# A change to a kernel

A Trainium2 kernel in Tile. Each change is traced through the code before it is run; then its result is given, and at the end why.

## The inputs

From the reference program:

~~~python
D_MODEL = 2048
BATCH = 1
SEQ = 1024
DEPTH = 1
D_MIX = D_MODEL
RWKV_W = D_MIX // 2
HGRN_W = D_MIX - RWKV_W
RWKV_HEAD = 64
RWKV_HEADS = RWKV_W // RWKV_HEAD
HGRN_EXPAND = 128
HGRN_HEADS = HGRN_W // HGRN_EXPAND
HGRN_DV = HGRN_W // HGRN_HEADS
DECAY_LORA = 96
A_LORA = 96
CHUNK = 64
NORM_EPS = 1e-6
LNX_EPS = 64e-5
N_RWKV_COLS = 4 * RWKV_W + DECAY_LORA + A_LORA
N_HGRN_COLS = 4 * HGRN_W
N_IN = N_RWKV_COLS + N_HGRN_COLS
kernel_name = "hymba_rwkv7_hgrn2_layer"
_first_inputs = setup_inputs
_narrow_inputs = setup_inputs
_drawn_inputs = setup_inputs
def setup_inputs(seed: int = 0) -> dict:
    key = jax.random.key(seed)
    ks = jax.random.split(key, 20)
    f32 = jnp.float32
    nrm = lambda k, s, sc: (jax.random.normal(k, s, f32) * sc)
    return {
        "x": nrm(ks[0], (BATCH, SEQ, D_MODEL), 1.0),
        "norm_g": 1.0 + nrm(ks[1], (DEPTH, D_MODEL), 0.02),
        "w_in": nrm(ks[2], (DEPTH, D_MODEL, N_IN), D_MODEL ** -0.5),
        "mu": jax.random.uniform(ks[3], (DEPTH, N_RWKV_COLS), f32, 0.0, 1.0),
        "w0": jax.random.uniform(ks[4], (DEPTH, RWKV_W), f32, -4.0, 0.0),
        "w2": nrm(ks[5], (DEPTH, DECAY_LORA, RWKV_W), 0.1),
        "a0": nrm(ks[6], (DEPTH, RWKV_W), 0.1),
        "a2": nrm(ks[7], (DEPTH, A_LORA, RWKV_W), 0.1),
        "k_k": 0.85 + nrm(ks[8], (DEPTH, RWKV_W), 0.02),
        "k_a": 1.0 + nrm(ks[9], (DEPTH, RWKV_W), 0.02),
        "r_k": nrm(ks[10], (DEPTH, RWKV_HEADS, RWKV_HEAD), 0.1),
        "lnx_w": 1.0 + nrm(ks[11], (DEPTH, RWKV_W), 0.02),
        "lnx_b": nrm(ks[12], (DEPTH, RWKV_W), 0.01),
        "hgrn_norm_g": 1.0 + nrm(ks[13], (DEPTH, HGRN_W), 0.02),
        "lb_param": nrm(ks[14], (DEPTH + 1, HGRN_W), 0.1),
        "w_out": nrm(ks[15], (DEPTH, D_MIX, D_MODEL), D_MIX ** -0.5),
        "final_g": 1.0 + nrm(ks[16], (D_MODEL,), 0.02),
    }
def setup_inputs(seed=0):
    import zlib
    import numpy as np
    out = dict(_first_inputs(seed))
    spreads = {}
    factors = {'a0': 4.554,
     'k_k': 8.0,
     'k_a': 8.0,
     'lnx_w': 8.0,
     'lnx_b': 8.0,
     'hgrn_norm_g': 7.459,
     'final_g': 2.899}
    for name, (base, spread) in spreads.items():
        noise = np.random.default_rng([zlib.crc32(name.encode()), seed]).standard_normal(out[name].shape)
        drawn = base * np.exp(spread * noise) if base else spread * noise
        out[name] = __import__('jax').numpy.asarray(drawn.astype(out[name].dtype))
    for name, factor in factors.items():
        out[name] = (out[name] * factor).astype(out[name].dtype)
    return out
def setup_inputs(seed=0):
    out = dict(_narrow_inputs(seed))
    wider = {'k_k': 11.39,
     'k_a': 3.76,
     'lnx_w': 5.09,
     'lnx_b': 10.34,
     'hgrn_norm_g': 4.25,
     'final_g': 3.26}
    for name, times in wider.items():
        mean = out[name].mean()
        out[name] = (mean + times * (out[name] - mean)).astype(out[name].dtype)
    return out
def setup_inputs(seed=0):
    import zlib
    import numpy as np
    out = dict(_drawn_inputs(seed))
    spreads = {}
    factors = {}
    for name, (base, spread) in spreads.items():
        noise = np.random.default_rng([zlib.crc32(name.encode()), seed]).standard_normal(out[name].shape)
        drawn = base * np.exp(spread * noise) if base else spread * noise
        out[name] = __import__('jax').numpy.asarray(drawn.astype(out[name].dtype))
    for name, factor in factors.items():
        out[name] = (out[name] * factor).astype(out[name].dtype)
    return out
~~~

## The kernel

This version passes the check below. Parts that the changes do not touch are left out, as marked.

~~~python
import math
from functools import partial
from contextlib import ExitStack
import numpy as np
import concourse.bass as bass
import concourse.tile as tile
from concourse import mybir
F32 = mybir.dt.float32
F32R = mybir.dt.float32r
U8 = mybir.dt.uint8
AF = mybir.ActivationFunctionType
ALU = mybir.AluOpType
AX = mybir.AxisListType
P = 128
T = 1024
D = 2048
W = 1024
HT = 512
NK = D // P
NP = 8
LORA = 96
KS = 8
C0 = math.exp(-0.5)
NORM_EPS = 1e-6
LNX_EPS = 64e-5
# ... lines 26 to 31 left out
CID, CBU, CPB, CPK, CBO, CO2, CRS, CIQ, NCST = 0, 128, 256, 512, 768, 896, 898, 1410, 1666
LEVELS = (1, 2, 4, 8, 16, 32)
def shape_constants():
    c = np.zeros((P, NCST), np.float32)
    p = np.arange(P)
    c[:, CID : CID + P] = np.eye(P)
    hs, ss = (p // 32) % 2, 32 * (p // 64) + p % 32
    c[:, CBU : CBU + P] = hs[:, None] == (p // 64)[None, :]
    t = np.arange(64)
    for base, s in ((CPB, ss), (CPK, p % 64)):
        le = s[:, None] <= t[None, :]
        lt = s[:, None] < t[None, :]
        c[:, base : base + 256] = np.concatenate([le, lt, lt, le], axis=1)
    c[:, CBO : CBO + P] = (p // 64)[:, None] == (p // 64)[None, :]
    c[:, CO2 : CO2 + 2] = (p // 64)[:, None] == np.arange(2)[None, :]
    c[:, CRS : CRS + HT] = (np.arange(HT) % 64 != 0)[None, :]
    q = p // 32
    iq = np.arange(8)[None, :, None] + 8 * q[:, None, None] == np.arange(32)[None, None, :]
    c[:, CIQ : CIQ + 256] = iq.reshape(P, 256)
    m = np.zeros((P, P + 64 * len(LEVELS)), np.float32)
    m[:, :P] = np.eye(P)
    u = np.arange(64)
    for l, b in enumerate(LEVELS):
        lo = 2 * b * (u // b)
        m[:, P + 64 * l : P + 64 * (l + 1)] = (p[:, None] >= lo) & (p[:, None] < lo + b)
    return c, m
class Layer:
    def __init__(self, ctx, tc):
        self.tc, self.nc = tc, tc.nc
        self.sq = self.nc.sync
        self.cp = ctx.enter_context(tc.tile_pool(name="const", bufs=1))
        self.ps = ctx.enter_context(tc.tile_pool(name="ps", bufs=1, space=bass.MemoryType.PSUM))
        self.dr = ctx.enter_context(tc.tile_pool(name="dr", bufs=1, space=bass.MemoryType.DRAM))
    def constants(self, cst, msk, vecs):
        nc, cp = self.nc, self.cp
        self.cst = cp.tile([P, CIQ], F32, name="cst")
        self.csrc = cst
        self.msk = cp.tile([P, P + 64 * len(LEVELS)], U8, name="msk")
        self.vec = cp.tile([P, NVEC], F32, name="vec")
# ... lines 71 to 73 left out
        self.ident = self.cst[:, CID : CID + P]
        self.mhalf = cp.tile([P, 8], F32, name="mhalf")
        nc.vector.memset(self.mhalf, -0.5)
        v = self.vec
        self.omu = cp.tile([P, 34], F32, name="omu")
        nc.vector.tensor_scalar(self.omu[:, 0:32], v[:, VMU : VMU + 32], -1.0, 1.0, op0=ALU.mult, op1=ALU.add)
        nc.vector.tensor_scalar(self.omu[:, 32:34], v[:, VMWD : VMWD + 2], -1.0, 1.0, op0=ALU.mult, op1=ALU.add)
        self.hw0 = cp.tile([P, NP], F32, name="hw0")
        self.ha0 = cp.tile([P, NP], F32, name="ha0")
        self.hka = cp.tile([P, NP], F32, name="hka")
        self.oka = cp.tile([P, NP], F32, name="oka")
        self.hhn = cp.tile([P, NP], F32, name="hhn")
# ... lines 86 to 89 left out
        mx = cp.tile([P, NP], F32, name="lbmx")
        e = cp.tile([P, 2, NP], F32, name="lbe")
# ... lines 92 to 97 left out
        lb = cp.tile([P, NP], F32, name="lb")
        nc.vector.tensor_tensor(lb, e[:, 0, :], mx, op=ALU.mult)
        self.fm = cp.tile([P, NP], F32, name="fm")
        self.fc = cp.tile([P, NP], F32, name="fc")
        nc.vector.tensor_scalar(self.fm, lb, -0.5, 0.5, op0=ALU.mult, op1=ALU.add)
        nc.vector.tensor_tensor(self.fc, lb, self.fm, op=ALU.add)
    def scan_state(self, ctx):
        nc = self.nc
        self.sp = ctx.enter_context(self.tc.tile_pool(name="scan", bufs=1))
        sp = self.sp
        mf = sp.tile([P, P + 64 * len(LEVELS)], F32, name="mf", tag="PB")
        nc.sync.dma_start(out=mf, in_=self.msrc)
        nc.gpsimd.tensor_copy(self.msk, mf)
        self.rstate = [self.dr.tile([P, P], F32, name=f"rstate{i}") for i in range(NP)]
        self.hstate = [self.dr.tile([P, P], F32, name=f"hstate{i}") for i in range(NP)]
        self.carry = sp.tile([P, 34], F32, name="carry")
        self.AT = sp.tile([P, 4, P], F32, name="AT")
        self.Ep = sp.tile([P, 8, 65], F32, name="Ep")
        self.Bb = sp.tile([P, 8, P], F32, name="Bb")
        self.Kb = sp.tile([P, 8, P], F32, name="Kb")
        self.Vt = sp.tile([P, 8, P], F32, name="Vt")
        self.TT = sp.tile([P, 8, P], F32, name="TT")
        self.Pb = sp.tile([64, 8, 64], F32, name="Pb")
        self.Xh = sp.tile([64, 8, 64], F32, name="Xh")
        for t in (self.AT, self.Bb, self.Kb, self.Vt, self.TT, self.Pb, self.Xh):
            nc.gpsimd.memset(t, 0.0)
        nc.gpsimd.memset(self.Ep[:, :, 0:1], 1.0)
    def psum(self, tag, bufs):
        return self.ps.tile([P, 512], F32, name=tag, tag=tag, bufs=bufs)
    def pg(self):
        return self.psum("g", 2)
    def pm(self):
        return self.psum("m", 3)
    def pc(self):
        return self.psum("c", 3)
    def tmp(self, name, bufs=1, n=HT, parts=P, tag=None):
        return self.sp.tile([parts, n], F32, name=name, tag=tag or name, bufs=bufs)
    def col_tile(self, name):
        return self.ap.tile([P, HT + 1], F32, name=name, tag="a", bufs=AB)
    def shifted(self, dst, ps, col, mu, half, rows=P):
        nc = self.nc
        s = self.col_tile("shift")
        nc.scalar.activation(s[:rows, 1:], ps[:rows, :], AF.Copy, scale=mu[:rows])
        if half == 0:
            nc.gpsimd.memset(s[:rows, 0:1], 0.0)
            nc.gpsimd.tensor_copy(self.carry[:rows, col : col + 1], s[:rows, HT : HT + 1])
        else:
            nc.gpsimd.tensor_copy(s[:rows, 0:1], self.carry[:rows, col : col + 1])
        nc.vector.scalar_tensor_tensor(
            dst, ps[:rows, :], self.omu[:rows, col : col + 1], s[:rows, 0:HT], op0=ALU.mult, op1=ALU.add
        )
    def rwkv_evac(self, which, i, half, ps):
        nc = self.nc
        mu = self.vec[:, VMU + 8 * which + i : VMU + 8 * which + i + 1]
        t = self.col_tile(("r_", "k_", "v_", "g_")[which])[:, 0:HT]
        self.shifted(t, ps, 8 * which + i, mu, half)
        if which == 3:
            th = self.tmp("th", 2)
            nc.scalar.activation(th, t, AF.Tanh, scale=0.5)
            nc.vector.scalar_tensor_tensor(t, th, 1.0, t, op0=ALU.add, op1=ALU.mult)
        return t
    def hgrn_evac(self, which, i, ps):
# ... lines 160 to 170 left out
        if which == 1:
            q = self.sp.tile([P, 4, 192], F32, name="hq", tag="hq")
# ... lines 173 to 179 left out
        nc.scalar.activation(th, ps, AF.Tanh, scale=0.5)
        g = self.tmp("hg")
        nc.vector.scalar_tensor_tensor(g, th, 1.0, ps, op0=ALU.add, op1=ALU.mult)
        return g
    def hgrn_scan(self, i, half, f, k, q, v, g, y):
        nc, ident = self.nc, self.ident
        nch = 4
        cs = [slice(c * P, (c + 1) * P) for c in range(nch)]
        pt = self.pm()
# ... lines 189 to 199 left out
        AT = self.AT
# ... lines 201 to 215 left out
        for l in range(1, 8):
# ... lines 217 to 228 left out
            nt = self.sp.tile([P, n], F32, name=f"tot{b}")
# ... lines 230 to 265 left out
        st = self.sp.tile([P, 5, P], F32, name="hst")
# ... lines 267 to 283 left out
        ss = self.tmp("hss", 1, 8)
        sq = self.tmp("th", 2)
# ... lines 286 to 293 left out
        on = self.tmp("on", tag="hv")
# ... lines 295 to 298 left out
        pt = self.pm()
# ... lines 300 to 303 left out
        self.sq.dma_start(out=y, in_=yt)
    def rwkv_scan(self, i, half, r, k, v, g, thwd, adm, w2, a2, lsc, xsc, y):
        nc, sp, ident, cst = self.nc, self.sp, self.ident, self.cst
        Ep, Bb, Kb, Vt, TT = self.Ep, self.Bb, self.Kb, self.Vt, self.TT
        col = slice(i * P, (i + 1) * P)
        one = lambda tile_, off=0: tile_[:, off + i : off + i + 1]
        ch = lambda x: x.rearrange("p (c t) -> p c t", t=64)
        wa = sp.tile([LORA, 2, P], F32, name="wa")
        self.sq.dma_start(out=wa[:, 0, :], in_=w2[:, col])
        self.sq.dma_start(out=wa[:, 1, :], in_=a2[:, col])
        S = sp.tile([P, P], F32, name="S")
        if half == 0:
            nc.gpsimd.memset(S, 0.0)
        else:
            self.sq.dma_start(out=S, in_=self.rstate[i])
        kk = self.tmp("kk")
        nc.scalar.activation(kk, k, AF.Copy, scale=one(self.vec, VKK))
        ksq = self.tmp("ksq")
# ... lines 322 to 328 left out
        nc.scalar.activation(thw, pz, AF.Tanh, scale=0.5, bias=one(self.hw0))
        nc.vector.tensor_scalar_add(thw, thw, 1.0)
        G = self.tmp("G", tag="km")
        nc.vector.tensor_tensor_scan(G, cst[:, CRS : CRS + HT], thw, initial=0.0, op0=ALU.mult, op1=ALU.add)
        nc.scalar.activation(Ep[:, :, 1:65], ch(G), AF.Exp, scale=-0.5 * C0)
        Em = self.tmp("Em")
        nc.scalar.activation(Em, G, AF.Exp, scale=0.5 * C0)
# ... lines 336 to 339 left out
        nc.scalar.activation(tha, pz, AF.Tanh, scale=0.5, bias=one(self.ha0))
        yield
        pn = self.pm()
        for c in range(8):
            nc.tensor.matmul(
                pn[0:64, 2 * c : 2 * c + 2], lhsT=ksq[:, 64 * c : 64 * c + 64], rhs=cst[:, CO2 : CO2 + 2],
                start=True, stop=True,
            )
        D2 = self.tmp("D2", 1, 8)
        for b in (0, 1):
            for h in (0, 1):
                nc.vector.tensor_scalar(
                    D2[64 * b + 32 * h : 64 * b + 32 * h + 32, :],
                    pn[32 * b : 32 * b + 32, h : 16 : 2],
                    1e-24, -2.0, op0=ALU.max, op1=ALU.mult,
                )
        nc.vector.reciprocal(D2, D2)
        yield
        AR = sp.tile([P, 4, 4, 64], F32, name="AR")
        par = lambda x: x.rearrange("p (j e t) -> p j e t", e=2, t=64)
        Ev = Ep.rearrange("p (j e) t -> p j e t", e=2)
        nc.vector.tensor_tensor(AR[:, :, 1:3, :], par(kk), Ev[:, :, :, 0:64], op=ALU.mult)
        yield
        km = self.tmp("km")
        nc.vector.tensor_scalar(km, tha, one(self.hka), one(self.oka), op0=ALU.mult, op1=ALU.add)
        nc.vector.tensor_tensor(km, km, k, op=ALU.mult)
        yield
        ab = k
        nc.vector.scalar_tensor_tensor(ab, tha, 1.0, kk, op0=ALU.add, op1=ALU.mult)
        yield
        for h in (0, 1):
            hp = slice(64 * h, 64 * h + 64)
            nc.vector.tensor_tensor(
                Bb.rearrange("p c (b h t) -> p c b h t", b=2, h=2)[hp, :, :, h, :],
                ab.rearrange("p (c b t) -> p c b t", b=2, t=32)[hp],
                Em.rearrange("p (c b t) -> p c b t", b=2, t=32)[hp],
                op=ALU.mult,
            )
            yield
        nc.vector.tensor_tensor(AR[:, :, 0:4:3, :], par(r), Ev[:, :, :, 1:65], op=ALU.mult)
        yield
        PB = sp.tile([P, 8, P], F32, name="PB")
        PBv = PB.rearrange("p (j e) t -> p j (e t)", e=2)
        for _ in range(PW):
            yield
        for q in (0, 1):
            yield
            pp = self.pm()
            for c in range(4 * q, 4 * q + 4):
                nc.tensor.matmul(
                    pp[:, (c % 4) * P : (c % 4 + 1) * P], lhsT=Bb[:, c, :],
                    rhs=AR[:, c // 2, 2 * (c % 2) : 2 * (c % 2) + 2, :], start=True, stop=True,
                )
            for c in range(4 * q, 4 * q + 4):
                nc.vector.scalar_tensor_tensor(
                    PB[:, c, :], pp[:, (c % 4) * P : (c % 4 + 1) * P], D2[:, c : c + 1],
                    cst[:, CPB + (c % 2) * P : CPB + (c % 2 + 1) * P], op0=ALU.mult, op1=ALU.mult,
                )
        yield
        q_ = self.sq
        for b in (0, 1):
            for h in (0, 1):
                rows = slice(64 * b + 32 * h, 64 * b + 32 * h + 32)
                for e in (0, 1):
                    q_.dma_start(
                        out=lsc[b, e::2, h, :, :].rearrange("j s t -> s j t"),
                        in_=PBv[rows, :, 64 + 64 * e + 32 * b : 96 + 64 * e + 32 * b],
                    )
        L = sp.tile([P, 32, 32], F32, name="L")
# ... lines 409 to 412 left out
        X = sp.tile([P, 8, 32], F32, name="X")
        self.sq.dma_start(out=X.rearrange("p j t -> p (j t)"), in_=self.csrc[:, CIQ : CIQ + 256])
        for h in (0, 1):
            hp = slice(64 * h, 64 * h + 64)
            nc.vector.tensor_tensor(Kb[hp, :, 64 * h : 64 * h + 64], ch(km)[hp], ch(Em)[hp], op=ALU.mult)
            yield
        for q in (0, 1):
# ... lines 420 to 422 left out
            for h in (0, 1):
                nc.scalar.copy(
                    Vt[64 * h : 64 * h + 64, 4 * q : 4 * q + 4, 64 * h : 64 * h + 64],
                    pt[0:64, :].rearrange("p (c h n) -> p c h n", c=4, h=2)[:, :, h, :],
                )
            yield
        PK = sp.tile([P, 8, P], F32, name="PK")
        for q in (0, 1):
            pp = self.pm()
            for c in range(4 * q, 4 * q + 4):
                nc.tensor.matmul(
                    pp[:, (c % 4) * P : (c % 4 + 1) * P], lhsT=Kb[:, c, :],
                    rhs=AR[:, c // 2, 2 * (c % 2) : 2 * (c % 2) + 2, :], start=True, stop=True,
                )
            nc.vector.tensor_tensor(
                PK[:, 4 * q : 4 * q + 4, :].rearrange("p (j e) t -> p j (e t)", e=2),
                pp.rearrange("p (j x) -> p j x", j=2),
                cst[:, CPK : CPK + 256].unsqueeze(1).broadcast_to([P, 2, 256]),
                op=ALU.mult,
            )
            yield
        rk = self.tmp("ksq")
        nc.vector.scalar_tensor_tensor(rk, km, one(self.vec, VRK), r, op0=ALU.mult, op1=ALU.mult)
        for h in (0, 1):
            for e in (0, 1):
                nc.scalar.copy(
                    self.Pb[32 * h : 32 * h + 32, e::2, 32 * h : 32 * h + 32],
                    PBv[32 * h : 32 * h + 32, :, 96 + 64 * e : 128 + 64 * e],
                )
# ... lines 452 to 459 left out
        Kt = sp.tile([P, 8, P], F32, name="Kt")
        for q in (0, 1):
            pt = self.pm()
            for c in range(4 * q, 4 * q + 4):
                nc.tensor.transpose(pt[:, (c % 4) * P : (c % 4 + 1) * P], Kb[:, c, :], ident)
            nc.scalar.copy(Kt[:, 4 * q : 4 * q + 4, :], pt.rearrange("p (c n) -> p c n", c=4))
            yield
        nc.gpsimd.memset(L.rearrange("p s t -> p (s t)")[:, 0:1024:33], 1.0)
        for t in range(1, 32):
            w = sp.tile([P, 8, 32], F32, name="Xw")
            nc.vector.tensor_tensor(
                w[:, :, 0 : t + 1], X[:, :, 0 : t + 1],
                L[:, 0 : t + 1, t].unsqueeze(1).broadcast_to([P, 8, t + 1]), op=ALU.mult,
            )
            nc.vector.tensor_reduce(X[:, :, t : t + 1], w[:, :, 0 : t + 1], axis=AX.X, op=ALU.add)
            if t % SUB == SUB - 1:
                yield
        q_.dma_start(
            out=xsc.rearrange("b c h (q s) t -> q (b c h) (s t)", q=4), in_=X.rearrange("p s t -> p (s t)")
        )
        Xl = sp.tile([64, 8, 32], F32, name="Xl", tag="X")
        q_.dma_start(out=Xl, in_=xsc[0].rearrange("c h s t -> (h s) c t"))
# ... lines 482 to 486 left out
        for b in (0, 1):
            for e in (0, 1):
                ab0 = 64 * (1 - e) + 32 * b
                for h in (0, 1):
                    q_.dma_start(
                        out=TT[ab0 : ab0 + 32, e::2, 64 * b + 32 * h : 64 * b + 32 * h + 32],
                        in_=xsc[b, e::2, h].rearrange("j s t -> s j t"),
                    )
        Bt = sp.tile([P, 8, P], F32, name="Bt", tag="L")
        for q in (0, 1):
            pt = self.pm()
            for c in range(4 * q, 4 * q + 4):
                nc.tensor.transpose(pt[:, (c % 4) * P : (c % 4 + 1) * P], Bb[:, c, :], ident)
            for c in range(4 * q, 4 * q + 4):
                nc.scalar.activation(
                    Bt[:, c, :], pt[:, (c % 4) * P : (c % 4 + 1) * P], AF.Copy, scale=D2[:, c : c + 1]
                )
            yield
            yield
        for _ in range(XWAIT):
            yield
        Xt = sp.tile([64, 8, 32], F32, name="Xt", tag="Xw")
# ... lines 509 to 516 left out
        Y1 = sp.tile([64, 8, 32], F32, name="Y1", tag="X")
# ... lines 518 to 520 left out
        p2 = self.pm()
# ... lines 522 to 525 left out
        for e in (0, 1):
            nc.scalar.copy(
                TT[64 * (1 - e) : 64 * (1 - e) + 32, e::2, 64:P],
                p2[0:32, :].rearrange("p (j e t) -> p j e t", e=2, t=64)[:, :, e, :],
# ... lines 530 to 533 left out
        Y = sp.tile([P, 4, P], F32, name="Y", tag="kk")
        for c in range(8):
            e = c % 2
            yr = slice(64 * e, 64 * e + 64)
            wc = Ep[:, c, 64:65]
            ps = self.pc()
            nc.tensor.matmul(ps[:, 0:P], lhsT=PK[:, c, :], rhs=Vt[:, c, :], start=True, stop=False)
            nc.tensor.matmul(ps[:, 0:P], lhsT=AR[:, c // 2, 2 * e : 2 * e + 2, :], rhs=S, start=False, stop=True)
            R = sp.tile([P, P], F32, name="R")
            nc.scalar.copy(R, ps[:, 0:P])
            SW = sp.tile([P, P], F32, name="SW")
            nc.scalar.activation(SW, S, AF.Copy, scale=wc)
            yield
            pu = self.pc()
            nc.tensor.matmul(pu[:, 0:P], lhsT=TT[:, c, :], rhs=R, start=True, stop=True)
            U = sp.tile([P, P], F32, name="U")
            nc.vector.tensor_tensor(U, pu[:, 0:P], cst[:, CBU : CBU + P], op=ALU.mult)
            pq = self.pc()
            nc.tensor.matmul(pq[:, 0:P], lhsT=Kt[:, c, :], rhs=Vt[:, c, :], start=True, stop=False)
            yield
            nc.tensor.matmul(pq[:, 0:P], lhsT=Bt[:, c, :], rhs=U, start=False, stop=True)
            nc.vector.scalar_tensor_tensor(S, pq[:, 0:P], wc, SW, op0=ALU.mult, op1=ALU.add)
            nc.tensor.matmul(ps[:, P : 2 * P], lhsT=PB[:, c, :], rhs=U, start=True, stop=True)
            nc.vector.tensor_tensor(Y[yr, c // 2, :], ps[yr, P : 2 * P], R[yr, :], op=ALU.add)
            yield
        if half == 0:
            self.sq.dma_start(out=self.rstate[i], in_=S)
        Yg = Y.rearrange("p j (h n) -> p (j h) n", h=2)
        st = self.sp.tile([P, 3, 8], F32, name="gn")
# ... lines 563 to 567 left out
        sq = self.tmp("th", 2)
# ... lines 569 to 582 left out
        pt = self.pm()
# ... lines 584 to 586 left out
        nc.vector.scalar_tensor_tensor(yt, pt, one(self.vec, VLW), bv, op0=ALU.mult, op1=ALU.add)
        nc.vector.scalar_tensor_tensor(yt, yt, 0.5, g, op0=ALU.mult, op1=ALU.mult)
        self.sq.dma_start(out=y, in_=yt)
    def split(self, hi, lo, src, engine=None):
        nc = self.nc
        nc.scalar.copy(hi, src)
        (engine or nc.vector).tensor_tensor(lo, src, hi.bitcast(F32), op=ALU.subtract)
    def weights(self, blocks):
        self.plan, self.part = [], 0
        self.raws, self.parts = [], []
        for w, col, n in blocks:
            ks = PART // max(n, P)
            self.plan += [(w, col, n, k, ks) for k in range(0, NK, ks)]
    def feed(self):
        nc, wp, plan = self.nc, self.wp, self.plan
        while len(self.raws) * 2 < min(self.part + DAHEAD, len(plan)):
            w, col, n, k, ks = plan[len(self.raws) * 2]
            raw = wp.tile([P, 2 * ks, PART // ks], F32, name="raw", bufs=RAWB)
# ... lines 605 to 609 left out
        while len(self.parts) < min(self.part + SAHEAD, len(plan)):
# ... lines 611 to 614 left out
            else:
                hi = wp.tile([P, ks, PART // ks], F32R, name="whi", bufs=WB)
                lo = wp.tile([P, ks, PART // ks], F32R, name="wlo", bufs=WB)
# ... lines 618 to 621 left out
        return self.parts[self.part - 1]
    def gemm(self, xs, evac, refill=None, last=False, ahead=None):
        nc = self.nc
        n = self.plan[self.part][2]
        ps = self.pg()
        for kk in range(NK):
# ... lines 628 to 645 left out
    def tile_product(self, ps, x, a, hi, lo, first, last):
        mm, ts = self.nc.tensor.matmul, slice(a * P, (a + 1) * P)
        mm(ps, lhsT=x[:, 0, ts], rhs=hi, start=first, stop=False)
        mm(ps, lhsT=x[:, 0, ts], rhs=lo, start=False, stop=False)
        mm(ps, lhsT=x[:, 1, ts], rhs=hi, start=False, stop=last)
    def out_gemm(self, xs, half, refill=None, last=False):
        _, col, n, _, ks = self.plan[self.part]
        self.odd = not self.odd
        ps = [t()[:, 0:n] for t in ((self.pg, self.pg, self.pc, self.pc) if self.odd else (self.pm, self.pm, self.pm, self.pc))]
        for kk in range(NK):
# ... lines 656 to 668 left out
        _, col, n, _, ks = self.plan[self.part]
# ... lines 670 to 682 left out
    def step(self):
        for lane in list(self.scans):
            todo = self.scans[lane]
            if next(todo[0], self) is self:
                todo.pop(0)
                if not todo:
                    del self.scans[lane]
    def queue(self, lane, scan):
        where = self.held if self.hold and lane == "out" else self.scans
        where.setdefault(lane, []).append(scan)
    def drain(self, lane):
        for scan in self.scans.pop(lane, []):
            for _ in scan:
                pass
    def release(self):
        for lane, todo in self.held.items():
            self.scans.setdefault(lane, []).extend(todo)
        self.held = {}
    def flush(self):
        if self.evac:
            self.evac()
        self.evac = None
    def rstd(self, ss, n, count):
        nc = self.nc
        nc.gpsimd.tensor_scalar(ss, ss, 1.0 / count, NORM_EPS, op0=ALU.mult, op1=ALU.add)
        nc.gpsimd.tensor_tensor(ss, ss, self.mhalf[:, 0:n], op=ALU.pow)
    def prep(self, xp, x, ng, half, xs):
        nc = self.nc
        xv = x[half * HT : (half + 1) * HT, :].rearrange("(a p) d -> p a d", p=P)
        ss = self.cp.tile([P, 4, 2], F32, name="xss")
        rs = self.cp.tile([P, 4], F32, name="xrs")
        xr = xp.tile([P, 4, D], F32, name="xr")
        sq = xp.tile([P, 2, D // 2], F32, name="sq")
# ... lines 716 to 733 left out
        for k in range(NK):
            pt = self.pm()
            xs.append(self.xp.tile([P, 2, HT], F32R, name="xs", tag="xs", bufs=NK))
# ... lines 737 to 744 left out
    def prep_ahead(self, x, ng, half, dst):
        nc = self.nc
        xv = x[half * HT : (half + 1) * HT, :].rearrange("(a p) d -> p a d", p=P)
        ss = self.cp.tile([P, 4, 4], F32, name="xsa")
# ... lines 749 to 756 left out
        rs = self.cp.tile([P, 4], F32, name="xra")
# ... lines 758 to 774 left out
    def refill(self, src, xs):
        nc, wp = self.nc, self.wp
        got = []
        for k in range(-YL, NK):
            while len(got) < min(k // 2 + YB, NK // 2):
                t = wp.tile([P, 2, HT], F32, name="raw", bufs=RAWB)
# ... lines 781 to 783 left out
            if k >= 0:
                x = self.xp.tile([P, 2, HT], F32R, name="xs", tag="xs", bufs=NK)
# ... lines 786 to 788 left out
    def out_evac(self, j, ps):
        ot = self.col_tile("ot")[:, 0:HT]
        self.nc.scalar.copy(ot, ps)
        self.queue("out", self.out_rows(j, ot))
# ... lines 793 to 797 left out
        pt = self.pm()
# ... lines 799 to 809 left out
    def out_square(self, half, a, col, n):
        nc, (h, ss) = self.nc, self.hs[half]
        sq = self.op.tile([P, HT], F32, name="sq", bufs=2)
        j = self.nss[half][a]
        self.nss[half][a] += 1
        nc.scalar.activation(sq[:, 0:n], h[a][:, col : col + n], AF.Square, accum_out=ss[:, a, j : j + 1])
    def out_gain(self, half, a, col, n):
        hc = self.hs[half][0][a][:, col : col + n]
        self.nc.vector.tensor_tensor(hc, hc, self.fg[:, col : col + n], op=ALU.mult)
    def out_add(self, half, a, col, ps):
        hc = self.hs[half][0][a][:, col : col + ps.shape[-1]]
        self.nc.vector.tensor_tensor(hc, hc, ps, op=ALU.add)
    def out_cols(self, half, col, ps):
        n = ps[0].shape[-1]
        for a in range(4):
            self.out_add(half, a, col, ps[a])
            yield
        for a in range(4):
            self.out_square(half, a, col, n)
            yield
        for a in range(4):
            self.out_gain(half, a, col, n)
            yield
    def out_load(self, x, half):
        nc, op = self.nc, self.op
        h = [op.tile([P, D], F32, name="h", bufs=4) for _ in range(4)]
        self.hs.append((h, op.tile([P, 4, 8], F32, name="oss", bufs=2)))
        for a in range(4):
            row = half * HT + a * P
            (nc.gpsimd if half else nc.sync).dma_start(out=h[a], in_=x[row : row + P, :])
            yield
    def out_store(self, out, half, a, last):
        nc, (h, ss) = self.nc, self.hs[half]
        rs = self.op.tile([P, 1], F32, name="hrs", bufs=4)
# ... lines 844 to 848 left out
        row = half * HT + a * P
# ... lines 850 to 860 left out
    def out_finish(self, out, half):
        for a in range(4):
            yield from self.out_store(out, half, a, D)
OWAIT = 16
PART = 512
LAST = 256
LASTK = PART // LAST
RAWB = 5
WB = 4
KH = 4
DAHEAD = 8
SAHEAD = 3
EVAC = 0
SUB = 1
XWAIT = 8
HW0 = 8
PREP = 3
HLOAD = 10
PW = 3
OW = 3
LW = 12
HW1 = 3
AB = 7
YB = 3
YL = 8
OPEN = 4
AHEAD = 2
def layer_kernel(tc, x, w_in, w2, a2, w_out, final_g, ng, vecs, cst, msk, out):
    nc = tc.nc
    with ExitStack() as ctx:
        ctx.enter_context(tc.manual_schedule())
        L = Layer(ctx, tc)
        L.xp = ctx.enter_context(tc.tile_pool(name="xs", bufs=1))
        L.wp = ctx.enter_context(tc.tile_pool(name="w", bufs=1))
        L.scans, L.held, L.hold, L.evac, L.hs = {}, {}, False, None, []
        L.nss = [4 * [0], 4 * [0]]
        ngt = L.cp.tile([P, NK], F32, name="ngt")
        nc.sync.dma_start(out=ngt, in_=ng)
        L.constants(cst, msk, vecs)
        ysc = [[L.dr.tile([P, HT], F32, name=f"y{h}_{j}") for j in range(NK)] for h in (0, 1)]
        xsc = [L.dr.tile([P, HT], F32, name=f"x1_{k}") for k in range(NK)]
# ... lines 902 to 912 left out
        L.ap = ctx.enter_context(tc.tile_pool(name="cols", bufs=1))
        xs = []
        with tc.tile_pool(name="x", bufs=1) as xp:
# ... lines 916 to 921 left out
        with ExitStack() as sctx:
            L.scan_state(sctx)
            for half in (0, 1):
                nxt = []
                lora = {}
                def wd(ps):
                    lora["w"] = L.tmp("thwd", 1, HT, LORA)
                    L.shifted(lora["w"], ps, 32, L.vec[:, VMWD : VMWD + 1], half, LORA)
                    nc.scalar.activation(lora["w"], lora["w"], AF.Tanh)
                def ad(ps):
                    lora["a"] = L.tmp("adm", 1, HT, LORA)
                    L.shifted(lora["a"], ps, 33, L.vec[:, VMAD : VMAD + 1], half, LORA)
                def rwkv(ps, which, i, half, got):
                    got[which] = L.rwkv_evac(which, i, half, ps)
                    if which == 3:
                        lsc = L.dr.tile([2, 8, 2, 32, 32], F32, name="lsc", bufs=2)
                        inv = L.dr.tile([2, 8, 2, 32, 32], F32, name="inv", bufs=2)
                        args = (got[0], got[1], got[2], got[3], lora["w"], lora["a"], w2, a2, lsc, inv)
                        L.queue("rwkv", L.rwkv_scan(i, half, *args, ysc[half][i]))
                def hgrn(ps, which, i, half, got):
                    got[which] = L.hgrn_evac(which, i, ps)
                    if which == 3:
                        args = (*got[0], got[1], got[2], got[3])
                        L.queue("hgrn", L.hgrn_scan(i, half, *args, ysc[half][NP + i]))
# ... lines 946 to 975 left out
        L.op = ctx.enter_context(tc.tile_pool(name="op", bufs=1))
        L.fg = L.op.tile([P, D], F32, name="fg")
        L.kept = [L.op.tile([P, NK, LAST], F32R, name=n) for n in ("khi", "klo")]
# ... lines 979 to 982 left out
        L.odd = False
# ... lines 984 to 994 left out
def pack(blocks):
    cols = []
    for b in blocks:
        b = np.asarray(b).reshape(-1)
        if b.size == LORA:
            b = np.concatenate([b, np.zeros(P - LORA, b.dtype)])
        cols.append(b.reshape(-1, P).T)
    return np.ascontiguousarray(np.concatenate(cols, axis=1))
def kernel(x, norm_g, w_in, mu, w0, w2, a0, a2, k_k, k_a, r_k, lnx_w, lnx_b, hgrn_norm_g, lb_param, w_out, final_g):
# ... lines 1004 to 1009 left out
    cst, msk = shape_constants()
# ... lines 1011 to 1024 left out
    aps = [nc.dram_tensor(f"in_{n}", a.shape, mybir.dt.from_np(a.dtype), kind="ExternalInput").ap() for n, a in ins.items()]
    aps.append(nc.dram_tensor("out", (T, D), F32, kind="ExternalOutput").ap())
# ... lines 1027 to 1031 left out
~~~

## The check

Each version is built for the chip and then run in the instruction-level simulator with its race detector on. The run must end, and the outputs must be finite and agree with the reference within bounds. A version can fail by a data race, a semaphore race, a deadlock, NaN or inf, wrong values, a read of memory that it has not written, or a refusal by the build. The simulator fills memory that was never written with NaN and refuses most reads of bytes that still belong to an earlier tile. Tile gives a tile its slot at its first write; tiles of one tag take their slots in the order in which the code first writes them, while other ready work may be reordered; a deadlock over slots is found when the kernel is built.

## Change 1, to the kernel above

~~~diff
--- before.py
+++ after.py
@@ -29,21 +29,17 @@
 VMU, VW0, VA0, VKK, VKA, VRK, VLW, VLB, VHN, VLP, VMWD, VMAD, NVEC = (
     0, 32, 40, 48, 56, 64, 72, 80, 88, 96, 112, 113, 114,
 )
-CID, CBU, CPB, CPK, CBO, CO2, CRS, CIQ, NCST = 0, 128, 256, 512, 768, 896, 898, 1410, 1666
+CID, CPK, CBO, CRS, CIQ, NCST = 0, 128, 384, 512, 1024, 1280
 LEVELS = (1, 2, 4, 8, 16, 32)
 def shape_constants():
     c = np.zeros((P, NCST), np.float32)
     p = np.arange(P)
     c[:, CID : CID + P] = np.eye(P)
-    hs, ss = (p // 32) % 2, 32 * (p // 64) + p % 32
-    c[:, CBU : CBU + P] = hs[:, None] == (p // 64)[None, :]
     t = np.arange(64)
-    for base, s in ((CPB, ss), (CPK, p % 64)):
-        le = s[:, None] <= t[None, :]
-        lt = s[:, None] < t[None, :]
-        c[:, base : base + 256] = np.concatenate([le, lt, lt, le], axis=1)
+    le = (p % 64)[:, None] <= t[None, :]
+    lt = (p % 64)[:, None] < t[None, :]
+    c[:, CPK : CPK + 256] = np.concatenate([le, lt, lt, le], axis=1)
     c[:, CBO : CBO + P] = (p // 64)[:, None] == (p // 64)[None, :]
-    c[:, CO2 : CO2 + 2] = (p // 64)[:, None] == np.arange(2)[None, :]
     c[:, CRS : CRS + HT] = (np.arange(HT) % 64 != 0)[None, :]
     q = p // 32
     iq = np.arange(8)[None, :, None] + 8 * q[:, None, None] == np.arange(32)[None, None, :]
@@ -105,21 +101,18 @@
         nc = self.nc
         self.sp = ctx.enter_context(self.tc.tile_pool(name="scan", bufs=1))
         sp = self.sp
-        mf = sp.tile([P, P + 64 * len(LEVELS)], F32, name="mf", tag="PB")
+        mf = sp.tile([P, P + 64 * len(LEVELS)], F32, name="mf", tag="BK")
         nc.sync.dma_start(out=mf, in_=self.msrc)
         nc.gpsimd.tensor_copy(self.msk, mf)
-        self.rstate = [self.dr.tile([P, P], F32, name=f"rstate{i}") for i in range(NP)]
+        self.rstate = [self.dr.tile([P, 64], F32, name=f"rstate{i}") for i in range(NP)]
         self.hstate = [self.dr.tile([P, P], F32, name=f"hstate{i}") for i in range(NP)]
         self.carry = sp.tile([P, 34], F32, name="carry")
         self.AT = sp.tile([P, 4, P], F32, name="AT")
         self.Ep = sp.tile([P, 8, 65], F32, name="Ep")
-        self.Bb = sp.tile([P, 8, P], F32, name="Bb")
-        self.Kb = sp.tile([P, 8, P], F32, name="Kb")
-        self.Vt = sp.tile([P, 8, P], F32, name="Vt")
-        self.TT = sp.tile([P, 8, P], F32, name="TT")
+        self.TT = sp.tile([P, 4, P], F32, name="TT")
         self.Pb = sp.tile([64, 8, 64], F32, name="Pb")
         self.Xh = sp.tile([64, 8, 64], F32, name="Xh")
-        for t in (self.AT, self.Bb, self.Kb, self.Vt, self.TT, self.Pb, self.Xh):
+        for t in (self.AT, self.TT, self.Pb, self.Xh):
             nc.gpsimd.memset(t, 0.0)
         nc.gpsimd.memset(self.Ep[:, :, 0:1], 1.0)
     def psum(self, tag, bufs):
@@ -304,18 +297,21 @@
         self.sq.dma_start(out=y, in_=yt)
     def rwkv_scan(self, i, half, r, k, v, g, thwd, adm, w2, a2, lsc, xsc, y):
         nc, sp, ident, cst = self.nc, self.sp, self.ident, self.cst
-        Ep, Bb, Kb, Vt, TT = self.Ep, self.Bb, self.Kb, self.Vt, self.TT
+        Ep, TT, q_ = self.Ep, self.TT, self.sq
         col = slice(i * P, (i + 1) * P)
         one = lambda tile_, off=0: tile_[:, off + i : off + i + 1]
         ch = lambda x: x.rearrange("p (c t) -> p c t", t=64)
+        par = lambda x: x.rearrange("p (j e t) -> p j e t", e=2, t=64)
+        hp = (slice(0, 64), slice(64, P))
         wa = sp.tile([LORA, 2, P], F32, name="wa")
-        self.sq.dma_start(out=wa[:, 0, :], in_=w2[:, col])
-        self.sq.dma_start(out=wa[:, 1, :], in_=a2[:, col])
-        S = sp.tile([P, P], F32, name="S")
-        if half == 0:
-            nc.gpsimd.memset(S, 0.0)
-        else:
-            self.sq.dma_start(out=S, in_=self.rstate[i])
+        q_.dma_start(out=wa[:, 0, :], in_=w2[:, col])
+        q_.dma_start(out=wa[:, 1, :], in_=a2[:, col])
+        X = sp.tile([P, 9, P], F32, name="Xs")
+        for h in (0, 1):
+            if half == 0:
+                nc.gpsimd.memset(X[hp[h], 0, hp[h]], 0.0)
+            else:
+                q_.dma_start(out=X[hp[h], 0, hp[h]], in_=self.rstate[i][hp[h], :])
         kk = self.tmp("kk")
         nc.scalar.activation(kk, k, AF.Copy, scale=one(self.vec, VKK))
         ksq = self.tmp("ksq")
@@ -340,26 +336,19 @@
         nc.scalar.activation(tha, pz, AF.Tanh, scale=0.5, bias=one(self.ha0))
         yield
         pn = self.pm()
-        for c in range(8):
-            nc.tensor.matmul(
-                pn[0:64, 2 * c : 2 * c + 2], lhsT=ksq[:, 64 * c : 64 * c + 64], rhs=cst[:, CO2 : CO2 + 2],
-                start=True, stop=True,
-            )
-        D2 = self.tmp("D2", 1, 8)
-        for b in (0, 1):
-            for h in (0, 1):
-                nc.vector.tensor_scalar(
-                    D2[64 * b + 32 * h : 64 * b + 32 * h + 32, :],
-                    pn[32 * b : 32 * b + 32, h : 16 : 2],
-                    1e-24, -2.0, op0=ALU.max, op1=ALU.mult,
-                )
-        nc.vector.reciprocal(D2, D2)
-        yield
-        AR = sp.tile([P, 4, 4, 64], F32, name="AR")
-        par = lambda x: x.rearrange("p (j e t) -> p j e t", e=2, t=64)
+        nc.tensor.matmul(pn, lhsT=cst[:, CBO : CBO + P], rhs=ksq, start=True, stop=True)
+        kn = self.tmp("kn", tag="ksq")
+        nc.vector.tensor_scalar(kn, pn, 1e-24, -2.0, op0=ALU.max, op1=ALU.mult)
+        nc.vector.reciprocal(kn, kn)
+        nc.gpsimd.tensor_tensor(kn, kn, kk, op=ALU.mult)
+        yield
+        LH = sp.tile([P, 2, 8, P], F32, name="LH")
+        LHv = LH.rearrange("p h (j e) (x t) -> p h j (e x) t", e=2, x=2)
         Ev = Ep.rearrange("p (j e) t -> p j e t", e=2)
-        nc.vector.tensor_tensor(AR[:, :, 1:3, :], par(kk), Ev[:, :, :, 0:64], op=ALU.mult)
-        yield
+        for h in (0, 1):
+            nc.gpsimd.tensor_tensor(
+                LHv[hp[h], h, :, 0:4:3, :], par(r)[hp[h]], Ev[hp[h], :, :, 1:65], op=ALU.mult
+            )
         km = self.tmp("km")
         nc.vector.tensor_scalar(km, tha, one(self.hka), one(self.oka), op0=ALU.mult, op1=ALU.add)
         nc.vector.tensor_tensor(km, km, k, op=ALU.mult)
@@ -367,88 +356,72 @@
         ab = k
         nc.vector.scalar_tensor_tensor(ab, tha, 1.0, kk, op0=ALU.add, op1=ALU.mult)
         yield
+        BK = sp.tile([P, 8, P], F32, name="BK")
+        for x, flip in ((ab, 0), (km, 1)):
+            for h in (0, 1):
+                nc.vector.tensor_tensor(BK[hp[h], :, hp[h ^ flip]], ch(x)[hp[h]], ch(Em)[hp[h]], op=ALU.mult)
+                yield
         for h in (0, 1):
-            hp = slice(64 * h, 64 * h + 64)
             nc.vector.tensor_tensor(
-                Bb.rearrange("p c (b h t) -> p c b h t", b=2, h=2)[hp, :, :, h, :],
-                ab.rearrange("p (c b t) -> p c b t", b=2, t=32)[hp],
-                Em.rearrange("p (c b t) -> p c b t", b=2, t=32)[hp],
-                op=ALU.mult,
-            )
-            yield
-        nc.vector.tensor_tensor(AR[:, :, 0:4:3, :], par(r), Ev[:, :, :, 1:65], op=ALU.mult)
-        yield
-        PB = sp.tile([P, 8, P], F32, name="PB")
-        PBv = PB.rearrange("p (j e) t -> p j (e t)", e=2)
+                LHv[hp[h], h, :, 1:3, :], par(kn)[hp[h]], Ev[hp[h], :, :, 0:64], op=ALU.mult
+            )
+            yield
+        PA = sp.tile([P, 8, 64], F32, name="PA")
+        PR = sp.tile([P, 8, 64], F32, name="PR")
         for _ in range(PW):
             yield
-        for q in (0, 1):
-            yield
-            pp = self.pm()
-            for c in range(4 * q, 4 * q + 4):
-                nc.tensor.matmul(
-                    pp[:, (c % 4) * P : (c % 4 + 1) * P], lhsT=Bb[:, c, :],
-                    rhs=AR[:, c // 2, 2 * (c % 2) : 2 * (c % 2) + 2, :], start=True, stop=True,
+        for h in (0, 1):
+            for q in (0, 1):
+                pp = self.pm()
+                cs = slice(4 * q, 4 * q + 4)
+                for c in range(4 * q, 4 * q + 4):
+                    nc.tensor.matmul(
+                        pp[:, (c % 4) * P : (c % 4 + 1) * P], lhsT=BK[hp[h], c, :], rhs=LH[hp[h], h, c, :],
+                        start=True, stop=True,
+                    )
+                pv = pp.rearrange("p (j x) -> p j x", j=2)
+                nc.scalar.copy(PA[hp[h], cs, :].rearrange("p (j e) t -> p j (e t)", e=2), pv[hp[h], :, 64:192])
+                nc.vector.tensor_tensor(
+                    LH[hp[1 - h], h, cs, :].rearrange("p (j e) t -> p j (e t)", e=2),
+                    pv[hp[1 - h]],
+                    cst[hp[1 - h], CPK : CPK + 256].unsqueeze(1).broadcast_to([64, 2, 256]),
+                    op=ALU.mult,
                 )
-            for c in range(4 * q, 4 * q + 4):
-                nc.vector.scalar_tensor_tensor(
-                    PB[:, c, :], pp[:, (c % 4) * P : (c % 4 + 1) * P], D2[:, c : c + 1],
-                    cst[:, CPB + (c % 2) * P : CPB + (c % 2 + 1) * P], op0=ALU.mult, op1=ALU.mult,
+                nc.vector.tensor_tensor(
+                    PR[hp[h], cs, :].rearrange("p (j e) t -> p j e t", e=2),
+                    pv.rearrange("p j (x t) -> p j x t", t=64)[hp[h], :, 0:4:3, :],
+                    cst[hp[h], CPK : CPK + 64].unsqueeze(1).unsqueeze(1).broadcast_to([64, 2, 2, 64]),
+                    op=ALU.mult,
                 )
-        yield
-        q_ = self.sq
+                yield
+                yield
         for b in (0, 1):
             for h in (0, 1):
-                rows = slice(64 * b + 32 * h, 64 * b + 32 * h + 32)
-                for e in (0, 1):
-                    q_.dma_start(
-                        out=lsc[b, e::2, h, :, :].rearrange("j s t -> s j t"),
-                        in_=PBv[rows, :, 64 + 64 * e + 32 * b : 96 + 64 * e + 32 * b],
-                    )
+                q_.dma_start(
+                    out=lsc[b, :, h].rearrange("c s t -> s c t"),
+                    in_=PA[64 * h + 32 * b : 64 * h + 32 * b + 32, :, 32 * b : 32 * b + 32],
+                )
         L = sp.tile([P, 32, 32], F32, name="L")
         q_.dma_start(
             out=L.rearrange("p s t -> p (s t)"),
             in_=lsc.rearrange("b c h s t -> (b c h) (s t)").unsqueeze(0).broadcast_to([4, 32, 1024]),
         )
-        X = sp.tile([P, 8, 32], F32, name="X")
-        self.sq.dma_start(out=X.rearrange("p j t -> p (j t)"), in_=self.csrc[:, CIQ : CIQ + 256])
-        for h in (0, 1):
-            hp = slice(64 * h, 64 * h + 64)
-            nc.vector.tensor_tensor(Kb[hp, :, 64 * h : 64 * h + 64], ch(km)[hp], ch(Em)[hp], op=ALU.mult)
-            yield
+        Xi = sp.tile([P, 8, 32], F32, name="X")
+        q_.dma_start(out=Xi.rearrange("p j t -> p (j t)"), in_=self.csrc[:, CIQ : CIQ + 256])
         for q in (0, 1):
             pt = self.pm()
             for c in range(4 * q, 4 * q + 4):
                 nc.tensor.transpose(pt[0:64, (c % 4) * P : (c % 4 + 1) * P], v[:, 64 * c : 64 * c + 64], ident)
             for h in (0, 1):
                 nc.scalar.copy(
-                    Vt[64 * h : 64 * h + 64, 4 * q : 4 * q + 4, 64 * h : 64 * h + 64],
+                    X[hp[1 - h], 4 * q : 4 * q + 4, hp[h]],
                     pt[0:64, :].rearrange("p (c h n) -> p c h n", c=4, h=2)[:, :, h, :],
                 )
-            yield
-        PK = sp.tile([P, 8, P], F32, name="PK")
-        for q in (0, 1):
-            pp = self.pm()
-            for c in range(4 * q, 4 * q + 4):
-                nc.tensor.matmul(
-                    pp[:, (c % 4) * P : (c % 4 + 1) * P], lhsT=Kb[:, c, :],
-                    rhs=AR[:, c // 2, 2 * (c % 2) : 2 * (c % 2) + 2, :], start=True, stop=True,
-                )
-            nc.vector.tensor_tensor(
-                PK[:, 4 * q : 4 * q + 4, :].rearrange("p (j e) t -> p j (e t)", e=2),
-                pp.rearrange("p (j x) -> p j x", j=2),
-                cst[:, CPK : CPK + 256].unsqueeze(1).broadcast_to([P, 2, 256]),
-                op=ALU.mult,
-            )
             yield
         rk = self.tmp("ksq")
         nc.vector.scalar_tensor_tensor(rk, km, one(self.vec, VRK), r, op0=ALU.mult, op1=ALU.mult)
         for h in (0, 1):
-            for e in (0, 1):
-                nc.scalar.copy(
-                    self.Pb[32 * h : 32 * h + 32, e::2, 32 * h : 32 * h + 32],
-                    PBv[32 * h : 32 * h + 32, :, 96 + 64 * e : 128 + 64 * e],
-                )
+            nc.scalar.copy(self.Pb[32 * h : 32 * h + 32, :, 32 * h : 32 * h + 32], PA[64 * h : 64 * h + 32, :, 32:64])
         yield
         yield
         pb = self.pm()
@@ -457,25 +430,25 @@
         nc.vector.tensor_tensor(bv, pb, v, op=ALU.mult)
         nc.scalar.activation(bv, bv, AF.Identity, bias=one(self.vec, VLB))
         yield
-        Kt = sp.tile([P, 8, P], F32, name="Kt")
+        BKt = sp.tile([P, 8, P], F32, name="BKt")
         for q in (0, 1):
             pt = self.pm()
             for c in range(4 * q, 4 * q + 4):
-                nc.tensor.transpose(pt[:, (c % 4) * P : (c % 4 + 1) * P], Kb[:, c, :], ident)
-            nc.scalar.copy(Kt[:, 4 * q : 4 * q + 4, :], pt.rearrange("p (c n) -> p c n", c=4))
+                nc.tensor.transpose(pt[:, (c % 4) * P : (c % 4 + 1) * P], BK[:, c, :], ident)
+            nc.scalar.copy(BKt[:, 4 * q : 4 * q + 4, :], pt.rearrange("p (c n) -> p c n", c=4))
             yield
         nc.gpsimd.memset(L.rearrange("p s t -> p (s t)")[:, 0:1024:33], 1.0)
         for t in range(1, 32):
             w = sp.tile([P, 8, 32], F32, name="Xw")
             nc.vector.tensor_tensor(
-                w[:, :, 0 : t + 1], X[:, :, 0 : t + 1],
+                w[:, :, 0 : t + 1], Xi[:, :, 0 : t + 1],
                 L[:, 0 : t + 1, t].unsqueeze(1).broadcast_to([P, 8, t + 1]), op=ALU.mult,
             )
-            nc.vector.tensor_reduce(X[:, :, t : t + 1], w[:, :, 0 : t + 1], axis=AX.X, op=ALU.add)
+            nc.vector.tensor_reduce(Xi[:, :, t : t + 1], w[:, :, 0 : t + 1], axis=AX.X, op=ALU.add)
             if t % SUB == SUB - 1:
                 yield
         q_.dma_start(
-            out=xsc.rearrange("b c h (q s) t -> q (b c h) (s t)", q=4), in_=X.rearrange("p s t -> p (s t)")
+            out=xsc.rearrange("b c h (q s) t -> q (b c h) (s t)", q=4), in_=Xi.rearrange("p s t -> p (s t)")
         )
         Xl = sp.tile([64, 8, 32], F32, name="Xl", tag="X")
         q_.dma_start(out=Xl, in_=xsc[0].rearrange("c h s t -> (h s) c t"))
@@ -489,20 +462,9 @@
                 ab0 = 64 * (1 - e) + 32 * b
                 for h in (0, 1):
                     q_.dma_start(
-                        out=TT[ab0 : ab0 + 32, e::2, 64 * b + 32 * h : 64 * b + 32 * h + 32],
+                        out=TT[ab0 : ab0 + 32, :, 64 * h + 32 * b : 64 * h + 32 * b + 32],
                         in_=xsc[b, e::2, h].rearrange("j s t -> s j t"),
                     )
-        Bt = sp.tile([P, 8, P], F32, name="Bt", tag="L")
-        for q in (0, 1):
-            pt = self.pm()
-            for c in range(4 * q, 4 * q + 4):
-                nc.tensor.transpose(pt[:, (c % 4) * P : (c % 4 + 1) * P], Bb[:, c, :], ident)
-            for c in range(4 * q, 4 * q + 4):
-                nc.scalar.activation(
-                    Bt[:, c, :], pt[:, (c % 4) * P : (c % 4 + 1) * P], AF.Copy, scale=D2[:, c : c + 1]
-                )
-            yield
-            yield
         for _ in range(XWAIT):
             yield
         Xt = sp.tile([64, 8, 32], F32, name="Xt", tag="Xw")
@@ -525,39 +487,50 @@
             )
         for e in (0, 1):
             nc.scalar.copy(
-                TT[64 * (1 - e) : 64 * (1 - e) + 32, e::2, 64:P],
-                p2[0:32, :].rearrange("p (j e t) -> p j e t", e=2, t=64)[:, :, e, :],
+                TT[64 * (1 - e) : 64 * (1 - e) + 32].rearrange("p j (h b t) -> p j h b t", h=2, b=2)[:, :, :, 1, :],
+                p2[0:32, :].rearrange("p (j e h t) -> p j e h t", e=2, h=2, t=32)[:, :, e],
             )
         yield
         yield
         yield
         Y = sp.tile([P, 4, P], F32, name="Y", tag="kk")
         for c in range(8):
-            e = c % 2
-            yr = slice(64 * e, 64 * e + 64)
+            j, e = c // 2, c % 2
+            yr, ar = hp[e], hp[1 - e]
             wc = Ep[:, c, 64:65]
             ps = self.pc()
-            nc.tensor.matmul(ps[:, 0:P], lhsT=PK[:, c, :], rhs=Vt[:, c, :], start=True, stop=False)
-            nc.tensor.matmul(ps[:, 0:P], lhsT=AR[:, c // 2, 2 * e : 2 * e + 2, :], rhs=S, start=False, stop=True)
+            for h in (0, 1):
+                for x in (0, 1):
+                    nc.tensor.matmul(ps[hp[x], hp[h]], lhsT=LH[:, h, c, hp[x]], rhs=X[:, c, hp[h]], start=True, stop=True)
             R = sp.tile([P, P], F32, name="R")
             nc.scalar.copy(R, ps[:, 0:P])
-            SW = sp.tile([P, P], F32, name="SW")
-            nc.scalar.activation(SW, S, AF.Copy, scale=wc)
+            SW = sp.tile([P, 64], F32, name="SW")
+            for h in (0, 1):
+                nc.gpsimd.tensor_scalar_mul(SW[hp[h], :], X[hp[h], c, hp[h]], wc[hp[h]])
             yield
             pu = self.pc()
-            nc.tensor.matmul(pu[:, 0:P], lhsT=TT[:, c, :], rhs=R, start=True, stop=True)
-            U = sp.tile([P, P], F32, name="U")
-            nc.vector.tensor_tensor(U, pu[:, 0:P], cst[:, CBU : CBU + P], op=ALU.mult)
-            pq = self.pc()
-            nc.tensor.matmul(pq[:, 0:P], lhsT=Kt[:, c, :], rhs=Vt[:, c, :], start=True, stop=False)
-            yield
-            nc.tensor.matmul(pq[:, 0:P], lhsT=Bt[:, c, :], rhs=U, start=False, stop=True)
-            nc.vector.scalar_tensor_tensor(S, pq[:, 0:P], wc, SW, op0=ALU.mult, op1=ALU.add)
-            nc.tensor.matmul(ps[:, P : 2 * P], lhsT=PB[:, c, :], rhs=U, start=True, stop=True)
-            nc.vector.tensor_tensor(Y[yr, c // 2, :], ps[yr, P : 2 * P], R[yr, :], op=ALU.add)
+            for h in (0, 1):
+                nc.tensor.matmul(pu[hp[h], 0:64], lhsT=TT[ar, j, hp[h]], rhs=R[ar, hp[h]], start=True, stop=True)
+            nc.vector.tensor_copy(X[hp[0], c, hp[0]], pu[hp[0], 0:64])
+            nc.scalar.copy(X[hp[1], c, hp[1]], pu[hp[1], 0:64])
+            yield
+            if c < 7 or half == 0:
+                pq = self.pc()
+                for h in (0, 1):
+                    nc.tensor.matmul(pq[hp[h], 0:64], lhsT=BKt[:, c, hp[h]], rhs=X[:, c, hp[h]], start=True, stop=True)
+                for h in (0, 1):
+                    nc.vector.scalar_tensor_tensor(
+                        X[hp[h], c + 1, hp[h]], pq[hp[h], 0:64], wc[hp[h]], SW[hp[h], :], op0=ALU.mult, op1=ALU.add
+                    )
+            for h, py in ((0, ps), (1, pu)):
+                nc.tensor.matmul(
+                    py[yr, P : P + 64], lhsT=PR[hp[h], c, :], rhs=X[hp[h], c, hp[h]], start=True, stop=True
+                )
+                nc.vector.tensor_tensor(Y[yr, j, hp[h]], py[yr, P : P + 64], R[yr, hp[h]], op=ALU.add)
             yield
         if half == 0:
-            self.sq.dma_start(out=self.rstate[i], in_=S)
+            for h in (0, 1):
+                q_.dma_start(out=self.rstate[i][hp[h], :], in_=X[hp[h], 8, hp[h]])
         Yg = Y.rearrange("p j (h n) -> p (j h) n", h=2)
         st = self.sp.tile([P, 3, 8], F32, name="gn")
         nc.vector.tensor_reduce(st[:, 0, :].unsqueeze(2), Yg, axis=AX.X, op=ALU.add)
~~~

### Trace

1. Hunks in order.
 - Constants: CBU, CPB and CO2 go; CPK, CBO, CRS and CIQ move; NCST is 1280.
 - `scan_state`: `mf` takes tag "BK", `rstate` becomes [P, 64], Bb/Kb/Vt go, TT becomes [P, 4, P].
 - Scan head: `hp` is a tuple; X [P, 9, P] (tag "Xs") replaces S.
 - Norm: one matmul into `pn`, then `kn` on tag "ksq".
 - LH replaces AR and PK; BK replaces Bb and Kb; PA and PR replace PB.
 - DMAs to `lsc` and the `Pb` copies read PA; the identity tile becomes `Xi` (tag "X").
 - BKt replaces Kt and Bt; TT columns become (h, b, t).
 - Chunk loop: half-array matmuls into `ps`, `pu`, `pq`; state lives in X.

2. Constants. Printed users are CID, CPK, CBO, CRS and CIQ, all defined. CPK is `[le, lt, lt, le]` over p % 64, so both partition halves hold the same mask. Hidden lines that might name CBU, CPB or CO2 cannot be judged.

3. Tags. `mf` has 512 fp32 columns and BK 1024, so the tag takes the larger size; `mf` is written and copied before any BK write. `kn` reuses the one "ksq" slot: its first write is the `tensor_scalar` from `pn`, after the matmul has consumed `ksq`. `rk` takes the slot after kn's last reader, the `LHv[..., 1:3, :]` product. The big tiles shrink: four of 4096 bytes in `scan_state` leave 2048, and LH 8192, X 4608, BK, BKt, PA and PR replace AR, PB, PK, Kt and others. No space sum is needed.

4. Does moving the norm change the values? Old: row s of the products is scaled by D2[s] = -1/(2n_s), with kk raw on both sides. New: `kn` = -kk/(2n) sits on the t side and `ab` stays raw. U_t is then D2_t times its old value, and D2 leaves both the state update and PB. The triangular matrix changes by a diagonal similarity, so its inverse fits the new R. K products against `kn` carry the same D2_t. The algebra holds.

5. LH layout. `LHv` merges (e x) with strides 128 and 64. r goes to 0 and 3, `kn` to 1 and 2: even chunks hold [r, a], odd [a, r], as CPK expects. On rows hp[h] plane h is thus complete for c = 0..7. Rows hp[1-h] come from `pv[hp[1 - h]]`, 256 columns per j, j = 0..1 for each q. Every byte of LH is written before the chunk loop.

6. BK. flip 0 writes B_h at columns hp[h], flip 1 writes K_h at hp[1-h]. `lhsT=BK[hp[h], c, :]` (K=64, M=128) against `LH[hp[h], h, c, :]`, both from partition 64h, gives B products on rows hp[h] and K products on hp[1-h]. The matmul reads rows that the PSUM result does not overwrite. Four 128-column outputs fill one bank; h = 0 and h = 1 use different `pp` tiles, so different row tiles do not share a live bank.

7. PA is unmasked: does an upper entry leak? `pv[hp[h], :, 64:192]` takes a(e=0) and a(e=1). The inverse reads `L[:, 0 : t + 1, t]`, entries s <= t, and the diagonal is set to 1.0 by the memset. Entries s > t are never used. For Pb, s in 0..31 and t in 32..63 is always s < t. The DMA row 64h + 32b, column 32b matches `lsc[b, :, h]`. The Pb copy for h = 1 moves partition 64 to 32, both 32-aligned. Closed.

8. PR: x index 0 and 3 of `pv` are the r columns, masked by CPK's first 64 columns (`le`), shape [64, 2, 2, 64] on both sides. Vector inputs share start partition hp[h], and only one is in PSUM, which the Trainium skill's PSUM page requires.

9. TT. Rows 64(1-e)+32b, columns 64h+32b: diagonal blocks by DMA for all four j. p2's 64 columns were formerly 64 + 32h + t, so splitting them as (h, t) is right and they land in b=1. The block row b=1, column b=0 keeps the memset zero.

10. X, chunk 0: rows hp[h], columns hp[h] hold the state; rows hp[1-h] hold V_h from the `X[hp[1 - h], ...]` copies. `LH[:, h, c, hp[x]]` against `X[:, c, hp[h]]` sums state and V over 128 rows. All four 64 x 64 blocks of `ps` are written before `R` copies them. Each has start=True and accumulates nothing, so clearing the bits for its siblings loses no data. For e=0 a is in rows 64-127 = `ar`; for e=1 in rows 0-63. `pu[hp[h]]` receives U_h.
 SW reads the state before U overwrites it; that write-after-read is on X, which Tile tracks. `BKt[hp[h], c, hp[h]]` is B_h transposed and the other half K_h, matching U_h and V_h. The new state is pq*wc + SW, as before.
 Chunk 3 is the odd case with `yr` = 64-127, and Y receives head h in columns hp[h]. Chunk 7, half 0, writes slot 8, which `rstate` reads; in half 1 slot 8 is neither written nor read. Slot 8's off-diagonal is never read.

11. Row tiles in one bank: for odd c, `pu` is first written by row tile 0-63 and later by PR's h=1 tile at 64-127. Can they run together? The later matmul reads `X[hp[1], c, hp[1]]`, copied from the second `pu` matmul; the TensorE page says MATMULs complete in program order, so both have ended. For ps, the h=0 product needs U, which depends on R read out of ps. PSUM reads by ScalarE and VectorE of one tile are serialised by bank.

12. Slots of "c": three. `pu` now lives until the Y add for h=1, so ps, pu and pq are live together, exactly three. The next ps waits for pq's last reader, the state update, already issued; no cycle arises within the lane. Would another holder of "c" across a yield break this? `out_gemm` takes `pc`, but `L.odd = False` is set after the `with` closing the scan pool, and `out_gemm` reads it. `hgrn_scan` prints only `pm`, with its other lines left out; that remains open.

13. Pace: yields from `tha` to the chunk loop's preparation count 67 against 68 formerly, three per chunk in both. r is released about three steps later, v likewise. No large shift against the seven "a" slots. GpSimd's new operands (kn, kk, r, Ep, LH, X, SW) are all in SBUF, legal there.

14. Weighing: no fault follows from the printed lines. The riskiest access is the in-place X, holding state, then U, beside V; `SW` reading it before the copies, and `if c < 7 or half == 0` guarding slot 8, close it. The residual doubt is the hidden use of "c" slots or of old names. The forecast is a pass.

Verdict before the run: it passes the check (chance of passing: 80 in 100).

### Result

The version passed the check.

## Why change 1 passed

A near version failed with a data race:

~~~text
PsumBankConflict: PSUM bank conflict (core 0): PE WRITE(c_1471) and the earlier PE WRITE(c_1471) both use PSUM bank 5, partitions 0-31, and nothing orders them: the earlier instruction is PE instruction #668 and engine PE is only synchronized with PE instructions through #662. PSUM collision: two Tensor Engine matmuls from different row tiles (stationary operands at SBUF partitions 0 and 64, tiling mode 64x64) write the same PSUM bank quadrant (partitions 0-63 and 0-63) without ordering. The PE array runs different row tiles of one tiling mode concurrently; on trn2 this is NRT error 1004 (PSUM_COLLISION) at 4 or more fp32 columns per matmul and silently wrong sums at 1-2 columns.
[cut]
~~~

From that version to this one:

~~~diff
--- before.py
+++ after.py
@@ -523,10 +523,9 @@
                         X[hp[h], c + 1, hp[h]], pq[hp[h], 0:64], wc[hp[h]], SW[hp[h], :], op0=ALU.mult, op1=ALU.add
                     )
-            for h in (0, 1):
+            for h, py in ((0, ps), (1, pu)):
                 nc.tensor.matmul(
-                    ps[yr, P + 64 * h : P + 64 * h + 64], lhsT=PR[hp[h], c, :], rhs=X[hp[h], c, hp[h]],
-                    start=True, stop=True,
+                    py[yr, P : P + 64], lhsT=PR[hp[h], c, :], rhs=X[hp[h], c, hp[h]], start=True, stop=True
                 )
-            nc.vector.tensor_tensor(Y[yr, j, :], ps[yr, P : 2 * P], R[yr, :], op=ALU.add)
+                nc.vector.tensor_tensor(Y[yr, j, hp[h]], py[yr, P : P + 64], R[yr, hp[h]], op=ALU.add)
             yield
         if half == 0:
~~~

The easiest place to break is the pair of output products in the chunk loop. `lhsT=PR[hp[h], c, :]` starts at SBUF partition 0 for h = 0 and 64 for h = 1, so the two matmuls use different row tiles. Both write rows `yr`, and neither reads the other's result.

The near version put both into `ps[yr, P + 64 * h : P + 64 * h + 64]`, one bank and the same partitions. The message gives stationary operands at 0 and 64, one tile `c_1471`, bank 5 and output partitions 0-63 twice. The pair is these two products in an even chunk, where `yr` is 0-63: only their lines differ between the two versions, and this one passed. Disjoint columns do not help: by the message and the PSUM page, different row tiles may not write one bank quadrant together.

`for h, py in ((0, ps), (1, pu)):` gives each head its own live "c" tile, so its own bank. In `pu`, an odd chunk's earlier matmuls use row tile 0-63 (`ar`), but the h = 1 product reads X after `nc.scalar.copy(X[hp[1], c, hp[1]], pu[hp[1], 0:64])`, which needs them finished. In `ps`, the h = 0 product needs U, which comes through `R`, read from `ps`.

The trace in hindsight. The forecast was right. Step 11 decided it: it asked about row tiles in one bank and closed both `pu` and `ps` by real data dependences. It did not say outright that the two heads must not share a bank, the point the near version shows. Step 14 put its weight on the in-place X instead. Recounted: 67 yields against 68, with left-out lines excluded; three "c" tiles live together. Step 12 left hidden "c" users open, and step 2 left old constant names in hidden lines open; the pass settles both for this build. The left-out lines themselves stay unread, and a chip run is not run.

To carry over. When full-height matmuls are split into per-head halves starting at SBUF partitions 0 and 64, check each pair from different halves, in one tiling mode, that writes the same PSUM bank and quadrant: it needs a wait or an explicit drain between the two, or separate PSUM tiles, since disjoint columns and issue order do not protect it.
